# Two hybrid-attention transformer blocks with MLPs, embedding gate and final norm

A Trainium2 kernel in Tile, and a series of changes to it. Each change is traced through the code, then its result is given.

Weights stream in by `nc.sync` DMAs through a five-slot `raw` tag and are split into high and low F32R slabs, so each product is three TensorE matmuls in `mm3`. `linear` and `deep` walk the output tiles of most projections, accumulating in four PSUM banks of tag `mm`. Each finished bank is handed to an evacuation generator, and `side.evac()` advances the waiting generators by one step per `period`. Attention heads, normalisers and other side tasks are generators as well, stepped by `side.tick()` or through `side.first` and using the four PSUM banks of tag `at`. Semaphores derived from the tiles' reads and writes order the engines, while the order in which the generators are stepped fixes which write stands before which read.

## The inputs

The reference program's inputs, by name, type and shape:

~~~text
x: float32 [1, 256, 1024]
meta_tokens: float32 [16, 1024]
norm_gains: float32 [1, 4, 1024]
w_in: float32 [1, 1024, 5128]
b_forget: float32 [1, 8]
w_o_fox: float32 [1, 512, 1024]
w_o_sb: float32 [1, 512, 1024]
w_out: float32 [1, 1024, 1024]
w_up: float32 [1, 1024, 5632]
conv_w: float32 [1, 3, 5632]
conv_b: float32 [1, 5632]
w_down: float32 [1, 2816, 1024]
p_2: float32 [1, 1, 256, 256]
g_mix_2: float32 [1, 1024]
w_in_2: float32 [1, 1024, 8192]
lam_q1_2: float32 [1, 64]
lam_k1_2: float32 [1, 64]
lam_q2_2: float32 [1, 64]
lam_k2_2: float32 [1, 64]
g_diff_sub_2: float32 [1, 128]
g_ret_sub_2: float32 [1, 4, 256]
w_branch_diff_2: float32 [1, 1024, 1024]
w_branch_ret_2: float32 [1, 1024, 1024]
w_out_2: float32 [1, 1024, 1024]
g_mlp_2: float32 [1, 1024]
w_ff1_2: float32 [1, 1024, 4096]
w_ff2_2: float32 [1, 4096, 1024]
g_ple_2: float32 [1, 1024]
w_ple_gate_2: float32 [1, 1024, 1024]
w_ple_2: float32 [1, 256, 1024]
g_final_2: float32 [1024]
~~~

## The kernel

This version passes the check below. Parts that the changes do not touch are left out, as marked.

~~~python
from contextlib import ExitStack
import numpy as np
import concourse.bass as bass
import concourse.bass_isa as bass_isa
import concourse.tile as tile
from concourse import mybir
from concourse._compat import with_exitstack
F32 = mybir.dt.float32
F32R = mybir.dt.float32r
BF16 = mybir.dt.bfloat16
AF = mybir.ActivationFunctionType
ALU = mybir.AluOpType
AX = mybir.AxisListType
PSUM = bass.MemoryType.PSUM
P = 128
D = 1024
KD = D // P
L1 = 272
T0 = 14
NQ = L1 - T0
N2 = 256
FF1 = 2816
# ... lines 23 to 25 left out
EPS = 1e-6
NEG = -1.0e30
BIG = 2.0 ** 120
LAM_INIT = 0.2
SLAB = 8 * 264
SIGMOID = "sigmoid_and_others"
EXP_LN = "natural_log_exp_and_others"
AHEAD = 2
RAW = 5
WARM = 10
TOK1 = ((0, 128), (128, 128), (256, 16))
TOKQ = ((0, 86), (86, 86), (172, 86))
TOK2 = ((0, 128), (128, 128))
def f32(ap):
    return ap.bitcast(F32)
class Weights:
    def __init__(self, nc, raw, hi, lo, plan):
        self.nc, self.rawp, self.hip, self.lop = nc, raw, hi, lo
        self.plan = plan
        self.raw, self.parts = {}, {}
        self.loaded = 0
        self.units = 0
        self.todo = []
        self.at = 0
        self.share = self.lows = 0
    def load(self, upto):
        while self.loaded < min(upto, 2 * len(self.plan)):
            i, half = divmod(self.loaded, 2)
            src, nk, ncol = self.plan[i]
            k0, k1 = (nk // 2, nk) if half else (0, nk // 2)
            t = self.rawp.tile([P, SLAB // 2], F32, tag="raw", name="raw")
            v = t[:, :(k1 - k0) * ncol].rearrange("p (k c) -> p k c", k=k1 - k0)
            self.nc.sync.dma_start(v, src[k0 * P:k1 * P, :].rearrange("(k p) c -> p k c", p=P))
            self.raw[self.loaded] = t
            self.loaded += 1
    def split_unit(self):
# ... lines 62 to 65 left out
        if half == 0:
            self.parts[i] = (self.hip.tile([P, SLAB], F32R, tag="whi", name="whi"),
                             self.lop.tile([P, SLAB], F32R, tag="wlo", name="wlo"))
# ... lines 69 to 76 left out
    def finish(self):
        for lo, w, hi in self.todo:
            self.lows += 1
            eng = self.nc.gpsimd if self.share and self.lows % self.share == 0 else self.nc.vector
            eng.tensor_tensor(lo, w, f32(hi), ALU.subtract)
        self.todo = []
        self.load(self.units + RAW)
    def start(self, n=None):
        lead = self.units - 2 * self.at
        for _ in range(min(2 * AHEAD - lead, n or (2 if lead < 2 else 1))):
            self.split_unit()
    def pump(self, n=None):
        self.start(n)
        self.finish()
    def next(self):
        i = self.at
        while self.units < 2 * (i + 1):
            self.split_unit()
            self.finish()
        self.at = i + 1
        _, nk, ncol = self.plan[i]
        hi, lo = self.parts.pop(i)
        return (hi[:, :nk * ncol].rearrange("p (k c) -> p k c", k=nk),
                lo[:, :nk * ncol].rearrange("p (k c) -> p k c", k=nk))
class Side:
    def __init__(self):
        self.evacs, self.first = [], []
        self.active, self.queue = [], []
        self.clock = 0
        self.due = 0
    def add(self, gen, gap=2.0):
        self.queue.append((gen, gap))
    @staticmethod
    def step(gens):
        keep = []
        for g in gens:
            try:
                next(g)
                keep.append(g)
            except StopIteration:
                pass
        return keep
    def evac(self):
        self.first = self.step(self.first)
        keep = []
        for stage, g in sorted(self.evacs, key=lambda e: e[0]):
            if self.step([g]):
                keep.append((stage + 1, g))
        self.evacs = keep
    def tick(self):
        self.clock += 1
        self.active = self.step(self.active)
        if self.queue and self.clock >= self.due:
            g, gap = self.queue.pop(0)
            self.due = max(self.due + gap, self.clock + gap - 0.75)
            self.active += self.step([g])
    def flush(self):
        while self.evacs:
            self.evac()
    def drain(self):
        while self.queue or self.active:
            self.tick()
# ... lines 139 to 143 left out
):
    nc = tc.nc
    ctx.enter_context(tc.manual_schedule())
    cp = ctx.enter_context(tc.tile_pool(name="const", bufs=1))
    up = ctx.enter_context(tc.tile_pool(name="act", bufs=1))
    rawp = ctx.enter_context(tc.tile_pool(name="rawp", bufs=RAW))
    hip = ctx.enter_context(tc.tile_pool(name="hip", bufs=3))
    lop = ctx.enter_context(tc.tile_pool(name="lop", bufs=3))
    tp = ctx.enter_context(tc.tile_pool(name="tmp", bufs=2))
    sp = ctx.enter_context(tc.tile_pool(name="small", bufs=2))
    mmp = ctx.enter_context(tc.tile_pool(name="mm", bufs=4, space=PSUM))
    atp = ctx.enter_context(tc.tile_pool(name="at", bufs=4, space=PSUM))
    V, A, T, G = nc.vector, nc.scalar, nc.tensor, nc.gpsimd
    w_in, w_in_2 = w_in[0], w_in_2[0]
    plan = []
    def cols(w, c0, n, k0=0, nk=KD):
        plan.append((w[k0 * P:(k0 + nk) * P, c0:c0 + n], nk, n))
    def all_cols(w, c0, width, step=256, nk=KD):
        for c in range(c0, c0 + width, step):
            cols(w, c, step, 0, nk)
# ... lines 164 to 197 left out
    def unit(tag, dtype=F32, shape=(P, KD, N2)):
        return up.tile(list(shape), dtype, tag=tag, name=tag)
    tab = cp.tile([P, 256], F32, name="tab")
# ... lines 201 to 203 left out
    gc = cp.tile([P, 256], F32, name="gc")
# ... lines 205 to 229 left out
    dist = cp.tile([P, 384], F32, name="dist")
    G.dma_start(dist, table[:, 1092:1476])
    bf = cp.tile([8, 1], F32, name="bf")
    G.dma_start(bf, b_forget.rearrange("a h -> h a"))
    lamv = cp.tile([1, 4, 64], F32, name="lamv")
    for i, ap in enumerate((lam_q1, lam_q2, lam_k1, lam_k2)):
        G.dma_start(lamv[:, i, :], ap)
    ones = cp.tile([P, P], F32, name="ones")
    nones = cp.tile([P, P], F32, name="nones")
    ss0 = cp.tile([P, 3], F32, name="ss0")
    epsc = cp.tile([P, 1], F32, name="epsc")
    ccol = cp.tile([P, 3, 8], F32, name="ccol")
    identb = cp.tile([P, P], BF16, name="identb")
    maskb = cp.tile([P, 2, 418], BF16, name="maskb")
# ... lines 244 to 250 left out
    def bank(pool, tag):
        return pool.tile([P, 512], F32, tag=tag, name=tag)
    def at():
        return bank(atp, "at")
    def mm():
        return bank(mmp, "mm")
    def mul(o, a, b):
        V.tensor_tensor(o, a, b, ALU.mult)
    def add(o, a, b):
        V.tensor_tensor(o, a, b, ALU.add)
    def stt(o, a, s, b, op0=ALU.mult, op1=ALU.mult):
        V.scalar_tensor_tensor(out=o, in0=a, scalar=s, in1=b, op0=op0, op1=op1)
    def split(hi, lo, src):
        A.activation(hi, src, AF.Copy)
        V.tensor_tensor(lo, src, f32(hi), ALU.subtract)
    def split_gain(hi, lo, src, g):
        A.activation(hi, src, AF.Identity, scale=g)
        stt(lo, src, g, f32(hi), ALU.mult, ALU.subtract)
    def mm3(ps, sh, sl, mh, ml, first, last, part=None):
        if part != 1:
            T.matmul(ps, sh, mh, start=first, stop=False)
            T.matmul(ps, sl, mh, start=False, stop=False)
        if part != 0:
            T.matmul(ps, sh, ml, start=False, stop=last)
    def feat_tile(ps, W, c, m, X, k, kx, s0, n, first, last, part=None):
        mm3(ps[:m, :n], W[0][:, k, c:c + m], W[1][:, k, c:c + m],
            X[0](kx)[:, s0:s0 + n], X[1](kx)[:, s0:s0 + n], first, last, part)
    def chunks(hi, lo):
        return (lambda k: hi[:, k, :]), (lambda k: lo[:, k, :])
    def rstd_narrow(ss, rows, c, invn, cap=False):
        y0 = sp.tile([P, 16], F32, tag="ny", name="ny")[:rows, :c]
        t = sp.tile([P, 16], F32, tag="nt", name="nt")[:rows, :c]
        y = sp.tile([P, 16], F32, tag="nr", name="nr")[:rows, :c]
        hv = sp.tile([P, 16], F32, tag="nh", name="nh")[:rows, :c]
        if cap:
            v = sp.tile([P, 16], F32, tag="nv", name="nv")[:rows, :c]
            keep = sp.tile([P, 16], F32, tag="nk", name="nk")[:rows, :c]
            V.tensor_scalar(out=keep, in0=ss, scalar1=BIG, scalar2=None, op0=ALU.is_lt)
            V.tensor_scalar(out=v, in0=ss, scalar1=BIG, scalar2=invn, op0=ALU.min, op1=ALU.mult)
            V.tensor_scalar(out=v, in0=v, scalar1=EPS, scalar2=None, op0=ALU.add)
            low = sp.tile([P, 16], F32, tag="nl", name="nl")[:rows, :c]
            V.tensor_scalar(out=low, in0=v, scalar1=2.0 ** 60, scalar2=None, op0=ALU.is_le)
            stt(keep, low, 2.0 ** -32, keep, ALU.max, ALU.mult)
            stt(v, low, 2.0 ** -64, v, ALU.max, ALU.mult)
            A.activation(y0, v, AF.Ln)
            V.tensor_scalar(out=hv, in0=v, scalar1=-0.5, scalar2=None, op0=ALU.mult)
        else:
            A.activation(y0, ss, AF.Ln, bias=epsc[:rows, 0:1], scale=invn)
            V.tensor_scalar(out=hv, in0=ss, scalar1=-0.5 * invn, scalar2=-0.5 * EPS, op0=ALU.mult,
                            op1=ALU.add)
        A.activation(y0, y0, AF.Exp, scale=-0.5)
        if c <= 3:
            for i in range(c):
                stt(t[:, i:i + 1], y0[:, i:i + 1], y0[:, i:i + 1], hv[:, i:i + 1])
        else:
            mul(t, y0, y0)
            mul(t, t, hv)
        stt(y, t, 1.5, y0, ALU.add, ALU.mult)
        if cap:
            mul(y, y, keep)
        return y
    class Sums:
        def __init__(self, toks, count=KD, new=None, acc=False, early=False):
            self.toks, self.left, self.ps, self.new = toks, count, None, new or at
            self.acc, self.early, self.held = acc, early, None
        def tile(self, n):
            if self.acc and self.held is None:
                self.held = tp_tile("acc", n)
                return self.held
            return tp_tile("sq", n)
        def columns(self, sq):
            first = self.ps is None
            if first:
                self.ps = self.new()
            for i, (t0, n) in enumerate(self.toks):
                T.matmul(self.ps[:n, i:i + 1], sq[:, t0:t0 + n], ones[:, 0:1],
                         start=first and i == 0, stop=self.left == 0, skip_group_check=True)
        def add(self, sq):
            self.left -= 1
            if self.acc and self.left:
                if sq is not self.held:
                    add(self.held, self.held, sq)
                if self.left == 1 and self.early:
                    self.columns(self.held)
                return
            if self.acc and not self.early:
                self.columns(self.held)
            self.columns(sq)
        def rstd(self, invn=1.0 / D):
            rows = max(n for _, n in self.toks)
            n = len(self.toks)
            return rstd_narrow(self.ps[:rows, :n], rows, n, invn)
    def bcast(ps, y, toks):
        for i, (t0, n) in enumerate(toks):
            T.matmul(ps[:, t0:t0 + n], y[0:n, i:i + 1].to_broadcast([n, P]), ident[0:n, 0:n],
                     start=True, stop=True)
    def tp_tile(tag, n):
        if tag == "acc":
            return tp.tile([P, NQ], F32, tag="acc", name="acc", bufs=2)[:, :n]
        if n <= L1:
            return tp.tile([P, L1], F32, tag="s", name=tag, bufs=8)[:, :n]
        return tp.tile([P, 418], F32, tag="b", name=tag, bufs=7)[:, :n]
    def period(gen=None, finish=True):
        ws.start()
        side.evac()
        if gen is not None:
            side.evacs.append((0, gen))
        side.tick()
        if finish:
            ws.finish()
    def feat_tiles(slabs, X, s0, n):
        for _ in range(slabs):
            W = ws.next()
            for c in range(0, W[0].shape[2] - W[0].shape[2] % P, P):
                yield lambda ps, k, nk, part=None, W=W, c=c: feat_tile(
                    ps, W, c, P, X, k, k, s0, n, k == 0, k == nk - 1, part)
    def token_tiles(slabs, X):
        for _ in range(slabs):
            W = ws.next()
            for t in range(2):
                yield lambda ps, k, nk, W=W, ts=slice(t * P, (t + 1) * P): mm3(
                    ps[:, 0:256], X[0](k)[:, ts], X[1](k)[:, ts], W[0][:, k, :], W[1][:, k, :],
                    k == 0, k == nk - 1)
    def linear(tiles, nk, evac, wave=0, make=None, sums=None, after=None, settle=9, hold=0):
        j = 0
        if wave:
            for _ in range(settle):
                if side.evacs:
                    side.evac()
            got = [next(tiles) for _ in range(wave)]
            pss = [mm() for _ in got]
            sqs = []
            for k in range(nk):
                if make is not None:
                    sqs.append(make(k))
                for part in ((0, 1) if make is not None else (None,)):
                    for ps, f in zip(pss, got):
                        f(ps, k, nk, part)
                if sums is not None and k:
                    sums.add(sqs[k - 1])
                if k == nk - 2:
                    side.flush()
            if sums is not None:
                sums.add(sqs[nk - 1])
            if after is not None:
                side.first = side.step([after])
            for ps in pss:
                side.evacs.append((0, evac(ps, j)))
                side.tick()
                if after is None:
                    ws.pump()
                j += 1
        for f in tiles:
            ps = mm()
            for k in range(nk):
                f(ps, k, nk)
                if k == 4 and side.first:
                    side.first = side.step(side.first)
            period(evac(ps, j), j + 1 != hold)
            j += 1
    def deep(groups, kall, X, n, evac, hold=False):
        side.flush()
        for g in range(groups):
            pss = [mm(), mm()]
            for k0 in range(0, kall, 8):
                W = ws.next()
                nk = min(8, kall - k0)
                for t in range(2):
                    for k in range(nk):
                        feat_tile(pss[t], W, t * P, P, X, k, k0 + k, 0, n,
                                  k0 + k == 0, k0 + k == kall - 1)
                    last = k0 + nk == kall
                    period(evac(pss[t], 2 * g + t) if last else None,
                           not hold or not last or 2 * g + t + 1 < 2 * groups)
    R = cp.tile([P, KD, NQ], F32, name="R")
    xh = unit("xh", F32R, (P, KD, L1))
    xl = unit("xl", F32R, (P, KD, L1))
    X1 = chunks(xh, xl)
    zb = cp.tile([P, 512], BF16, name="zb")
    V.memset(zb, 0.0)
    ps = mm()
    for _ in range(WARM):
        T.matmul(ps, zb[:, 0:P], zb, start=True, stop=True)
# ... lines 434 to 441 left out
    def head_transpose(k):
        ps = at()
        ks = slice(k * P, (k + 1) * P)
        T.transpose(ps[:, 0:128], htok[:, 0, ks], ident)
        T.transpose(ps[:, 128:256], htok[:, 1, ks], ident)
        T.transpose(ps[:, 256:272], htok2[0:16, ks], ident[0:16, 0:16])
        return ps
    heads = {}
    junk = unit("u3", shape=(P, 2, D))
    def sumsq(o, src, acc):
        V.tensor_tensor_reduce(out=o, in0=src, in1=src, op0=ALU.mult, op1=ALU.add, scale=1.0,
                               scalar=0.0, accum_out=acc)
    sumsq(junk[0:16, 1], htok2[0:16, :], ss0[0:16, 2:3])
    def head_high(k):
        A.activation(xh[:, k, :], heads[k][:, 0:L1], AF.Identity, scale=gc[:, k:k + 1])
# ... lines 457 to 474 left out
    rb = up.tile([P, L1], F32, tag="rbA", name="rb")
    rb8 = up.tile([P, NQ], F32, tag="rbB", name="rb8")
    def first_stats():
        y = rstd_narrow(ss0, P, 3, 1.0 / D)
        yield
        ps = at()
        bcast(ps, y, TOK1)
        A.activation(rb, ps[:, :L1], AF.Copy)
        A.activation(rb8, ps[:, T0:L1], AF.Copy, scale=0.125)
    def set_up():
        A.activation(maskb.rearrange("p a c -> p (a c)"), mask32, AF.Copy)
        A.activation(identb, ident, AF.Copy)
        ps = at()
        T.transpose(ps[:, 32:73], grow[0:41, 1, :], ident[0:41, 0:41])
        T.transpose(ps[:, 73:161], grow[0:88, 2, :], ident[0:88, 0:88])
        T.transpose(ps[:, 161:249], grow[0:88, 3, :], ident[0:88, 0:88])
        A.activation(gc[:, 32:249], ps[:, 32:249], AF.Copy)
        V.tensor_scalar(out=gc[:, 40:41], in0=gc[:, 40:41], scalar1=1.0 - LAM_INIT, scalar2=None,
                        op0=ALU.mult)
        yield
    nlam = cp.tile([P, 1], F32, name="nlam")
    def lam_task():
        t = sp.tile([1, 2, 64], F32, tag="lt", name="lt")
        s = sp.tile([1, 4], F32, tag="ls", name="ls")
        mul(t, lamv[:, 0:2, :], lamv[:, 2:4, :])
        V.tensor_reduce(out=s[:, 0:2], in_=t, axis=AX.X, op=ALU.add)
        A.activation(s[:, 0:2], s[:, 0:2], AF.Exp)
        V.tensor_tensor(s[:, 2:3], s[:, 1:2], s[:, 0:1], ALU.subtract)
        V.tensor_scalar(out=s[:, 3:4], in0=s[:, 2:3], scalar1=-LAM_INIT, scalar2=None, op0=ALU.add)
        yield
        ps = at()
        T.matmul(ps[:, 0:1], ones[0:1, :], s[0:1, 3:4], start=True, stop=True)
        V.tensor_copy(nlam, ps[:, 0:1])
    G_MIX, G_DIFF, G_RET, G_MLP, G_PLE, G_FIN = 32, 40, 41, 49, 57, 65
    CW, CB = (73, 117, 161), 205
    def g1(i):
        return gc[:, i:i + 1]
    u4 = unit("u4", shape=(P, KD, L1))
# ... lines 513 to 553 left out
    def ev_k(k):
        def go(ps, c):
            mul(k[:, c, :], ps[:, :L1], rb)
            yield
        return go
    def ev_q(q, task, gap):
        def go(ps, c):
            mul(q[:, c, :], ps[:, :NQ], rb8)
            side.add(task(2 * c), gap)
            side.add(task(2 * c + 1), gap)
            yield
        return go
    def scores(S, m, k, q, c, r):
        T.matmul(S[:, 0:418], identb, maskb[:, m, :], start=True, stop=False, skip_group_check=True)
        k, q = k[r:r + 64, c, :], q[r:r + 64, c, :]
        T.matmul(S[:, 0:258], k[:, 0:128], q, start=False, stop=False, skip_group_check=True)
        T.matmul(S[:, 258:402], k[:, 128:256], q[:, 114:258], start=False, stop=False,
                 skip_group_check=True)
        T.matmul(S[0:16, 402:418], k[:, 256:272], q[:, 242:258], start=False, stop=True,
                 skip_group_check=True)
    pair = {}
    def fox(h):
        c, r = h // 2, 64 * (h % 2)
        S = at()
# ... lines 578 to 612 left out
    def sbk(h):
        c, r = h // 2, 64 * (h % 2)
        S = at()
# ... lines 616 to 643 left out
    def va_phase():
        W = None
        for i in range(2):
            units = ws.units
            W = W2 = None
            if i == 0:
# ... lines 650 to 652 left out
                for k in range(KD):
                    head_make(k)
                    if k == 0:
                        W = ws.next()
# ... lines 657 to 665 left out
            else:
                W = ws.next()
# ... lines 668 to 675 left out
        period(ev_f(ps))
    def at_offset(evac, j0):
        return lambda ps, j: evac(ps, j + j0)
    va_phase()
# ... lines 680 to 684 left out
    linear(feat_tiles(2, X1, 0, L1), KD, ev_k(kb))
    linear(feat_tiles(2, X1, T0, NQ), KD, ev_q(qb, sbk, 1.5))
    linear(feat_tiles(2, X1, 0, L1), KD, lambda ps, c: ev_v(ps, c, False))
    ga = unit("u0", shape=(P, KD, NQ))
    gb = unit("u1", shape=(P, KD, NQ))
    def ev_gate(ps, j):
        mul((ga if j < 8 else gb)[:, j % 8, :], ps[:, :NQ], rbq)
        yield
    linear(feat_tiles(8, X1, T0, NQ), KD, ev_gate)
    side.flush()
    side.drain()
    A.activation(ga, ga, AF.Sigmoid)
    A.activation(gb, gb, AF.Sigmoid)
    A.preload_act_table_set(EXP_LN)
    def ev_fox(ps, j):
        mul(ga[:, j, :], ps[:, :NQ], ga[:, j, :])
        yield
    xh = unit("xh", F32R, (P, KD, L1))
    xl = unit("xl", F32R, (P, KD, L1))
    X1 = chunks(xh, xl)
    def ev_mix(ps, j):
        t = tp_tile("t", NQ)
        mul(t, ps[:, :NQ], gb[:, j, :])
        add(t, t, ga[:, j, :])
        A.activation(xh[:, j, 0:NQ], t, AF.Copy)
        yield
        V.tensor_tensor(xl[:, j, 0:NQ], t, f32(xh[:, j, 0:NQ]), ALU.subtract)
    OB = (lambda k: Oh[:, 4 + k, :]), (lambda k: Ol[:, 4 + k, :])
    linear(feat_tiles(2, chunks(Oh, Ol), 0, NQ), 4, ev_fox)
    linear(feat_tiles(2, OB, 0, NQ), 4, ev_mix)
    ptok = unit("u4", shape=(P, 2, 256))
    G.dma_start(ptok, p_2[0, 0].rearrange("(t p) c -> p t c", p=P))
    pwr = unit("u0", shape=(P, 2, D))
    G.dma_start(pwr, w_ple[0].rearrange("(k p) c -> p k c", p=P))
    pwh, pwl = unit("u1", F32R, (P, 2, 768)), unit("u2", F32R, (P, 2, 768))
    pw = unit("u6", F32R, (P, 8, N2))
    ph, pl = pw[:, 0:2, :], pw[:, 2:4, :]
    raw = unit("u7", shape=(P, KD, NQ))
    def ev_raw(n, sums):
        def go(ps, j):
            sq = sums.tile(n)
            A.activation(sq, ps[:, :n], AF.Square)
            A.activation(raw[:, j, 0:n], ps[:, :n], AF.Copy)
            yield
            sums.add(sq)
        return go
    def p_prep():
        for k in range(2):
            ps = at()
            for t in range(2):
                T.transpose(ps[:, t * P:(t + 1) * P], ptok[:, t, k * P:(k + 1) * P], ident)
            yield
            split(ph[:, k, :], pl[:, k, :], ps[:, 0:N2])
        yield
        for k in range(2):
            split(pwh[:, k, :], pwl[:, k, :], pwr[:, k, 0:768])
            yield
        split(pw[:, 4:6, :], pw[:, 6:8, :], pwr[:, :, 768:1024])
    side.add(p_prep())
    sm = Sums(TOKQ, acc=True, early=True)
    linear(feat_tiles(4, X1, 0, NQ), KD, ev_raw(NQ, sm), wave=3, hold=KD)
    side.drain()
    ple = unit("ple")
    def residual(sums, toks, off, n, gout, gnext, fill):
        side.evac()
        fill(0)
        side.flush()
        y = sums.rstd()
        ws.finish()
        fill(1)
        pb = at()
        bcast(pb, y, toks)
        fill(2)
        hi = unit("xh", F32R, (P, KD, L1))
        lo = unit("xl", F32R, (P, KD, L1))
        sqs = {}
        def res(k):
            return R[:, k, off:off + n]
        def normed(k, eng):
            t = tp_tile("t", n)
            stt(t, raw[:, k, 0:n], g1(gout + k), pb[:, :n])
            eng.tensor_tensor(res(k), res(k), t, ALU.add)
        def high(k):
            A.activation(hi[:, k, 0:n], res(k), AF.Identity, scale=g1(gnext + k))
            sqs[k] = tp_tile("sq", n)
            A.activation(sqs[k], res(k), AF.Square)
        def make(k):
            if k == 0:
                normed(0, V)
                normed(1, G)
                high(0)
            if k + 2 < KD:
                normed(k + 2, G)
            if k + 1 < KD:
                high(k + 1)
            stt(lo[:, k, 0:n], res(k), g1(gnext + k), f32(hi[:, k, 0:n]), ALU.mult, ALU.subtract)
            if k in (2, 4):
                ws.start(1)
            if k in (3, 5):
                ws.finish()
            if k in (0, 1, 5, 6):
                fill(3)
            return sqs[k]
        return chunks(hi, lo), make
    def next_rstd(sums, n, dst, box, table=None):
        y = box["y"] = sums.rstd()
        if table is not None:
            A.preload_act_table_set(table)
        yield
        ps = at()
        bcast(ps, y, sums.toks)
        for d, s in dst:
            A.activation(d, ps[:, :n], AF.Copy, scale=s)
    def ple_filler(W, j0, pairs):
        X = chunks(ph, pl)
        todo = list(range(j0, j0 + 2 * sum(pairs), 2))
        held = []
        def fill(stage):
            if stage == 3:
                if held:
                    j, ps = held.pop(0)
                    A.activation(ple[:, j:j + 2, :].rearrange("p a c -> p (a c)"), ps, AF.Copy)
                return
            for _ in range(pairs[stage]):
                j = todo.pop(0)
                ps = at() if len(held) < 2 else mm()
                for i in range(2):
                    for k in range(2):
                        feat_tile(ps[:, i * N2:(i + 1) * N2], W, (j - j0 + i) * P, P, X, k, k, 0, N2,
                                  k == 0, k == 1)
                held.append((j, ps))
        return fill
    box = {}
    X2, make = residual(sm, TOKQ, 0, NQ, 8, 16, ple_filler((pwh, pwl), 0, (1, 1, 1)))
    fh = [unit(f"u{i}", F32R) for i in range(3)]
    fl = [unit(f"u{i + 3}", F32R) for i in range(3)]
    rb2 = up.tile([P, NQ], F32, tag="rbC", name="rb2")
    conv = {}
    def ev_conv(ps, j):
        g, i = divmod(j, 2)
        val = g % 2
        f = 2 * (g // 2) + i
        ch = f + KF1 * val
        ur = tp_tile("ur", NQ)
        mul(ur, ps[:, :NQ], rb2)
        t = tp.tile([P, 418], F32, tag="b", name="cv", bufs=7)[:, :N2]
        A.activation(t, ur[:, 2:258], AF.Identity, bias=g1(CB + ch), scale=g1(CW[2] + ch))
        yield
        stt(t, ur[:, 1:257], g1(CW[1] + ch), t, ALU.mult, ALU.add)
        stt(t, ur[:, 0:256], g1(CW[0] + ch), t, ALU.mult, ALU.add)
        if not val:
            A.activation(t, t, AF.Gelu_apprx_tanh)
            conv[f] = t
            return
        yield
        mul(t, t, conv.pop(f))
        A.activation(fh[f // 8][:, f % 8, :], t, AF.Copy)
        yield
        V.tensor_tensor(fl[f // 8][:, f % 8, :], t, f32(fh[f // 8][:, f % 8, :]), ALU.subtract)
    s1 = Sums(TOKQ)
    ws.share = 4
    linear(feat_tiles(KF1, X2, 0, NQ), KD, ev_conv, wave=3, make=make, sums=s1,
           after=next_rstd(s1, NQ, [(rb2, 1.0)], box))
    ws.share = 0
    raw = unit("u7", shape=(P, KD, NQ))
    sf = Sums(TOK2, acc=True, early=True)
    deep(4, KF1, (lambda k: fh[k // 8][:, k % 8, :], lambda k: fl[k // 8][:, k % 8, :]), N2,
         ev_raw(N2, sf), hold=True)
    A.preload_act_table_set(EXP_LN)
    X3, make = residual(sf, TOK2, 2, N2, 24, G_MIX, ple_filler(
        (pw[:, 4:6, :], pw[:, 6:8, :]), 6, (0, 1, 0)))
    Rx = R[:, :, 2:258]
    rb3 = up.tile([P, N2], F32, tag="rbA", name="rb3")
    rbn = up.tile([P, N2], F32, tag="rbB", name="rbn")
    rbk = up.tile([P, N2], F32, tag="rbC", name="rbk")
    q2 = unit("u0")
    k2 = unit("u1")
    va = unit("u2", shape=(P, 2, D))
    u3 = unit("u3")
    qr, kr = u3[:, 0:4, :], u3[:, 4:8, :]
    vr = unit("u4", shape=(P, 2, D))
    yr = unit("u7")
    ya = None
    def ev_to(dst, scale, j0=0, task=None):
        def go(ps, j):
            mul(dst[:, j0 + j, :], ps[:, :N2], scale)
            if task is not None:
                side.add(task(j0 + j), 3.0)
            yield
        return go
    def ev_tokens(dst):
        def go(ps, j):
            c, t = divmod(j, 2)
            A.activation(dst[:, t, c * 256:(c + 1) * 256], ps[:, 0:256], AF.Identity,
                         scale=r3[:, t:t + 1])
            yield
        return go
    ssd = cp.tile([P, 16], F32, name="ssd")
    ssr = cp.tile([P, 8], F32, name="ssr")
    def diff(h):
        al = tp_tile("al", 384)
        A.activation(al, dist, AF.Copy, scale=float(2.0 ** -(h + 1)))
        S = [at(), at()]
        for c in range(2):
# ... lines 889 to 893 left out
        st = sp.tile([P, 8], F32, tag="st", name="st")
        for c in range(2):
            for t, (a, b) in enumerate(((0, 128), (128, 384))):
                i = 2 * c + t
                V.tensor_tensor_reduce(out=nl[c][:, a:b], in0=S[c][:, a:b], in1=al[:, a:b],
                                       op0=ALU.add, op1=ALU.min, scale=1.0, scalar=3.0e38,
                                       accum_out=st[:, i:i + 1])
                A.activation(nl[c][:, a:b], nl[c][:, a:b], AF.Exp, bias=st[:, i:i + 1], scale=-1.0,
                             accum_out=st[:, 4 + i:5 + i])
        yield
        rs = sp.tile([P, 4], F32, tag="rs", name="rs")
        V.reciprocal(rs, st[:, 4:8])
        V.tensor_scalar(out=rs[:, 2:4], in0=rs[:, 2:4], scalar1=nlam, scalar2=None, op0=ALU.mult)
        for t, (a, b) in enumerate(((0, 128), (128, 384))):
            V.tensor_scalar(out=nl[1][:, a:b], in0=nl[1][:, a:b], scalar1=rs[:, 2 + t:3 + t],
                            scalar2=None, op0=ALU.mult)
            stt(nl[0][:, a:b], nl[0][:, a:b], rs[:, t:t + 1], nl[1][:, a:b], ALU.mult, ALU.add)
        pt = at()
        for i in range(3):
            T.transpose(pt[:, i * P:(i + 1) * P], nl[0][:, i * P:(i + 1) * P], ident)
        yield
        aT = tp_tile("aT", 384)
# ... lines 916 to 932 left out
    def diff_norm():
        y = rstd_narrow(ssd, P, 16, 2.0, cap=True)
        yield
        for h in range(8):
            ps = at()
            bcast(ps, y[:, 2 * h:2 * h + 2], TOK2)
            yield
            t = tp_tile("t", N2)
            stt(t, ya[:, h, :], g1(G_DIFF), ps[:, 0:N2])
            split(yah[:, h, :], yal[:, h, :], t)
# ... lines 943 to 964 left out
    def ret(h):
        dec = tp_tile("dec", 384)
        G.dma_start(dec, table[:, 1476 + 384 * h:1860 + 384 * h])
        S = at()
# ... lines 969 to 987 left out
        s = Sums(TOK2, 2)
        s.add(sq[0])
        s.add(sq[1])
        yield
        V.tensor_copy(ssr[:, 2 * h:2 * h + 2], s.ps[:, 0:2])
    sx = Sums(TOK2)
    def ev_qk(ps, j):
        return ev_to(q2 if j < 2 else k2, rbn if j < 2 else rb3)(ps, j % 2)
    linear(feat_tiles(2, X3, 0, N2), KD, ev_qk, wave=3, make=make, sums=sx,
           after=next_rstd(sx, N2, [(rbn, -0.125), (rb3, 1.0), (rbk, 128.0 ** -0.5)], box))
    r3 = cp.tile([P, 2], F32, name="r3")
    V.tensor_copy(r3, box["y"])
    linear(token_tiles(4, X3), KD, ev_tokens(va))
    side.flush()
    ya = unit("u5")
    side.add(diff(0), 3.0)
    side.add(diff(1), 3.0)
    for j in (2, 4, 6):
        linear(feat_tiles(1, X3, 0, N2), KD, ev_to(q2, rbn, j))
        linear(feat_tiles(1, X3, 0, N2), KD, ev_to(k2, rb3, j, diff))
    linear(feat_tiles(2, X3, 0, N2), KD, ev_to(qr, rb3))
    linear(feat_tiles(2, X3, 0, N2), KD, ev_to(kr, rbk))
    linear(token_tiles(4, X3), KD, ev_tokens(vr))
    side.flush()
    for h in range(4):
        side.add(ret(h))
    gr = unit("u6")
    linear(feat_tiles(4, X3, 0, N2), KD, ev_to(gr, rb3))
    yah = unit("u0", F32R)
    yal = unit("u1", F32R)
    gate_a = unit("u2")
    side.add(diff_norm(), 1.0)
    yrh = unit("u3", F32R)
    linear(feat_tiles(4, X3, 0, N2), KD, ev_to(gate_a, rb3))
    side.flush()
    side.drain()
    yrl = unit("u5", F32R)
    side.add(ret_norm(), 1.0)
    gate_r = unit("u4")
    linear(feat_tiles(4, X3, 0, N2), KD, ev_to(gate_r, rb3))
    side.flush()
    def ev_brd(ps, j):
        mul(gate_a[:, j, :], ps[:, :N2], gate_a[:, j, :])
        yield
    linear(feat_tiles(4, chunks(yah, yal), 0, N2), KD, ev_brd)
    side.drain()
    A.activation(gate_r, gate_r, AF.Sigmoid)
    A.preload_act_table_set(EXP_LN)
    mh = unit("xh", F32R, (P, KD, L1))
    ml = unit("xl", F32R, (P, KD, L1))
    def ev_brr(ps, j):
        t = tp_tile("t", NQ)[:, :N2]
        mul(t, ps[:, :N2], gate_r[:, j, :])
        add(t, t, gate_a[:, j, :])
        A.activation(mh[:, j, 0:N2], t, AF.Copy)
        yield
        V.tensor_tensor(ml[:, j, 0:N2], t, f32(mh[:, j, 0:N2]), ALU.subtract)
    linear(feat_tiles(4, chunks(yrh, yrl), 0, N2), KD, ev_brr)
    side.flush()
    xh = unit("u3", F32R)
    xl = unit("u5", F32R)
    def ev_x(hi, lo, scale, gain, sums):
        def go(ps, j):
            r = Rx[:, j, :]
            if scale is None:
                add(r, ps[:, :N2], r)
            else:
                t = tp_tile("t", N2)
                mul(t, ps[:, :N2], scale)
                add(r, r, t)
            A.activation(hi[:, j, :], r, AF.Identity, scale=g1(gain + j))
            sq = sums.tile(N2)
            A.activation(sq, r, AF.Square)
            yield
            stt(lo[:, j, :], r, g1(gain + j), f32(hi[:, j, :]), ALU.mult, ALU.subtract)
            sums.add(sq)
        return go
    s2 = Sums(TOK2, acc=True)
    linear(feat_tiles(4, chunks(mh, ml), 0, N2), KD, ev_x(xh, xl, None, G_MLP, s2), wave=3)
    gh = [unit(f"u{i}", F32R) for i in (0, 1, 2, 4)]
    gl = [unit(f"u{i}", F32R) for i in (6, 7)]
    rbs = up.tile([P, N2], F32, tag="rbA", name="rbs")
    def ev_ff1(ps, j):
        t = tp_tile("t", NQ)[:, :N2]
        A.activation(t, ps[:, :N2], AF.Relu)
        hi, lo = gh[j // 8][:, j % 8, :], gl[j // 8][:, j % 8, :]
        mul(t, t, t)
        A.activation(hi, t, AF.Copy)
        yield
        V.tensor_tensor(lo, t, f32(hi), ALU.subtract)
    side.evac()
    gl += [unit(t, F32R, (P, KD, L1))[:, :, 0:N2] for t in ("xh", "xl")]
    linear(feat_tiles(16, chunks(xh, xl), 0, N2), KD, ev_ff1, wave=3, settle=0)
    side.flush()
    def square_rb():
        yield from next_rstd(s2, N2, [(rbs, 1.0)], box)
        mul(rbs, rbs, rbs)
    side.add(square_rb())
    xh2 = unit("u3", F32R)
    xl2 = unit("u5", F32R)
    s3 = Sums(TOK2, acc=True)
    deep(4, KF2, (lambda k: gh[k // 8][:, k % 8, :], lambda k: gl[k // 8][:, k % 8, :]), N2,
         ev_x(xh2, xl2, rbs, G_PLE, s3))
    side.evac()
    rb5 = up.tile([P, N2], F32, tag="rbB", name="rb5")
    yo = unit("u0", shape=(P, 2, D))
    ob = []
    def ev_ple_gate(ps, j):
        t = tp_tile("t", NQ)[:, :N2]
        r = Rx[:, j, :]
        mul(t, ps[:, :N2], rb5)
        A.activation(t, t, AF.Sigmoid)
        yield
        mul(t, t, ple[:, j, :])
        add(r, r, t)
        A.activation(t, r, AF.Identity, scale=g1(G_FIN + j))
        sq = s4.tile(N2)
        A.activation(sq, r, AF.Square)
        if j == 7:
            A.preload_act_table_set(EXP_LN)
        yield
        s4.add(sq)
        if j % 4 == 0:
            ob.extend([at(), at()])
        for i in range(2):
            o = ob[2 * (j // 4) + i]
            T.transpose(o[:, (j % 4) * P:(j % 4 + 1) * P], t[:, i * P:(i + 1) * P], ident)
    s4 = Sums(TOK2, KD, mm, True)
    linear(feat_tiles(4, chunks(xh2, xl2), 0, N2), KD, ev_ple_gate, wave=3, settle=0,
           after=next_rstd(s3, N2, [(rb5, 1.0)], box, SIGMOID))
    side.flush()
    y = s4.rstd()
    for i in range(2):
        A.activation(yo[:, i, 0:512], ob[i], AF.Identity, scale=y[:, i:i + 1])
        V.tensor_scalar(out=yo[:, i, 512:1024], in0=ob[2 + i], scalar1=y[:, i:i + 1], scalar2=None,
                        op0=ALU.mult)
        nc.sync.dma_start(out[0, i * P:(i + 1) * P, :], yo[:, i, :])
def _table():
    p = np.arange(P, dtype=np.float64)[:, None]
    t = np.zeros((P, 3012), np.float64)
    t[:, 0:128] = np.eye(P)
    t[:, 128:256] = -(p >= np.arange(P)[None, :]).astype(np.float64)
    q = np.concatenate([np.arange(T0, L1), np.arange(128, L1), np.arange(256, L1)])[None, :]
    s = p + np.concatenate([np.zeros(258), np.full(144, 128.0), np.full(16, 256.0)])[None, :]
    t[:, 256:674] = np.where((s <= q) & (s < L1), 0.0, NEG)
    t[:, 674:1092] = np.where((s < q) & (s < L1), 0.0, NEG)
    d = np.concatenate([p - np.arange(128)[None, :], p + 128 - np.arange(256)[None, :]], axis=1)
    t[:, 1092:1476] = np.where(d >= 0, d, -NEG)
    for h in range(4):
        lg = np.log(1.0 - 2.0 ** (-5.0 - h))
        r = np.concatenate([np.arange(256)[None, :] - p, np.arange(128)[None, :] - p], axis=1)
        t[:, 1476 + 384 * h:1860 + 384 * h] = np.where(r >= 0, np.exp(lg * np.maximum(r, 0)), 0.0)
    return t.astype(np.float32)
_INS = ['x', 'meta_tokens', 'norm_gains', 'w_in', 'b_forget', 'w_o_fox', 'w_o_sb', 'w_out', 'w_up',
# ... lines 1142 to 1144 left out
_OUTS = [((1, 256, 1024), 'float32')]
def kernel(**inputs):
# ... lines 1147 to 1153 left out
    for name in _INS:
        a = np.ascontiguousarray(inputs[name])
        arrays[f"in_{name}_dram"] = a
        args.append(nc.dram_tensor(f"in_{name}_dram", a.shape, _mybir.dt.from_np(a.dtype), kind="ExternalInput").ap())
    for i, (shape, dtype) in enumerate(_OUTS):
        dt = _mybir.dt.from_np(np.dtype(dtype))
        args.append(nc.dram_tensor(f"out_{i}_dram", shape, dt, kind="ExternalOutput").ap())
# ... lines 1161 to 1165 left out
~~~

## The check

Each version is built for the chip and then run in the instruction-level simulator with its race detector on. The run must end, and the outputs must be finite and agree with the reference within bounds. A version can fail by a data race (a PSUM bank conflict among them), a semaphore race, a deadlock, NaN or inf, wrong values, a read of memory that it has not written, or a refusal by the build. The simulator fills memory that was never written with NaN and refuses most reads of bytes that still belong to an earlier tile. Tile gives a tile its slot at its first write; tiles of one tag take their slots in the order in which the code first writes them, while other ready work may be reordered; a deadlock over slots is found when the kernel is built.

## Change 1, to the kernel above

This one passes the check and is taken as given; a later change starts from it.

~~~diff
--- before.py
+++ after.py
@@ -1046,7 +1046,7 @@
     side.flush()
     xh = unit("u3", F32R)
     xl = unit("u5", F32R)
-    def ev_x(hi, lo, scale, gain, sums):
+    def ev_x(hi, lo, scale, gain, sums, turn=None):
         def go(ps, j):
             r = Rx[:, j, :]
             if scale is None:
@@ -1060,6 +1060,8 @@
             A.activation(sq, r, AF.Square)
             yield
             stt(lo[:, j, :], r, g1(gain + j), f32(hi[:, j, :]), ALU.mult, ALU.subtract)
+            if turn is not None:
+                turn(j, r)
             sums.add(sq)
         return go
     s2 = Sums(TOK2, acc=True)
~~~

## Change 2, on top of change 1

~~~diff
--- before.py
+++ after.py
@@ -368,9 +368,9 @@
         for _ in range(slabs):
             W = ws.next()
             for t in range(2):
-                yield lambda ps, k, nk, W=W, ts=slice(t * P, (t + 1) * P): mm3(
+                yield lambda ps, k, nk, part=None, W=W, ts=slice(t * P, (t + 1) * P): mm3(
                     ps[:, 0:256], X[0](k)[:, ts], X[1](k)[:, ts], W[0][:, k, :], W[1][:, k, :],
-                    k == 0, k == nk - 1)
+                    k == 0, k == nk - 1, part)
     def linear(tiles, nk, evac, wave=0, make=None, sums=None, after=None, settle=9, hold=0):
         j = 0
         if wave:
@@ -744,7 +744,7 @@
     sm = Sums(TOKQ, acc=True, early=True)
     linear(feat_tiles(4, X1, 0, NQ), KD, ev_raw(NQ, sm), wave=3, hold=KD)
     side.drain()
-    ple = unit("ple")
+    ple = unit("ple", shape=(P, 2, D))
     def residual(sums, toks, off, n, gout, gnext, fill):
         side.evac()
         fill(0)
@@ -795,27 +795,29 @@
         bcast(ps, y, sums.toks)
         for d, s in dst:
             A.activation(d, ps[:, :n], AF.Copy, scale=s)
-    def ple_filler(W, j0, pairs):
-        X = chunks(ph, pl)
-        todo = list(range(j0, j0 + 2 * sum(pairs), 2))
+    def ple_filler(W, w0, stages):
         held = []
         def fill(stage):
             if stage == 3:
                 if held:
-                    j, ps = held.pop(0)
-                    A.activation(ple[:, j:j + 2, :].rearrange("p a c -> p (a c)"), ps, AF.Copy)
+                    dst, src = held.pop(0)
+                    A.activation(dst, src, AF.Copy)
                 return
-            for _ in range(pairs[stage]):
-                j = todo.pop(0)
+            for toks, c0, n in stages[stage]:
                 ps = at() if len(held) < 2 else mm()
-                for i in range(2):
+                for i, t in enumerate(toks):
+                    ts = slice(t * P, (t + 1) * P)
                     for k in range(2):
-                        feat_tile(ps[:, i * N2:(i + 1) * N2], W, (j - j0 + i) * P, P, X, k, k, 0, N2,
-                                  k == 0, k == 1)
-                held.append((j, ps))
+                        mm3(ps[:, i * n:(i + 1) * n], ph[:, k, ts], pl[:, k, ts],
+                            W[0][:, k, c0 - w0:c0 - w0 + n], W[1][:, k, c0 - w0:c0 - w0 + n],
+                            k == 0, k == 1)
+                m = len(toks)
+                held.append((ple[:, toks[0]:toks[0] + m, c0:c0 + n],
+                             ps[:, 0:m * n].rearrange("p (a c) -> p a c", a=m)))
         return fill
     box = {}
-    X2, make = residual(sm, TOKQ, 0, NQ, 8, 16, ple_filler((pwh, pwl), 0, (1, 1, 1)))
+    X2, make = residual(sm, TOKQ, 0, NQ, 8, 16, ple_filler(
+        (pwh, pwl), 0, ([((0, 1), 512, 256)], [((0,), 0, 512)], [((1,), 0, 512)])))
     fh = [unit(f"u{i}", F32R) for i in range(3)]
     fl = [unit(f"u{i + 3}", F32R) for i in range(3)]
     rb2 = up.tile([P, NQ], F32, tag="rbC", name="rb2")
@@ -852,7 +854,7 @@
          ev_raw(N2, sf), hold=True)
     A.preload_act_table_set(EXP_LN)
     X3, make = residual(sf, TOK2, 2, N2, 24, G_MIX, ple_filler(
-        (pw[:, 4:6, :], pw[:, 6:8, :]), 6, (0, 1, 0)))
+        (pw[:, 4:6, :], pw[:, 6:8, :]), 768, ([], [((0, 1), 768, 256)], [])))
     Rx = R[:, :, 2:258]
     rb3 = up.tile([P, N2], F32, tag="rbA", name="rb3")
     rbn = up.tile([P, N2], F32, tag="rbB", name="rbn")
@@ -1087,43 +1089,50 @@
     side.add(square_rb())
     xh2 = unit("u3", F32R)
     xl2 = unit("u5", F32R)
-    s3 = Sums(TOK2, acc=True)
+    ob = []
+    def turn(j, r):
+        if j == 0:
+            ob.extend([at() for _ in range(4)])
+        for t in range(2):
+            T.transpose(ob[2 * t + j // 4][:, (j % 4) * P:(j % 4 + 1) * P], r[:, t * P:(t + 1) * P],
+                        ident)
+    s3 = Sums(TOK2, KD, mm, True)
     deep(4, KF2, (lambda k: gh[k // 8][:, k % 8, :], lambda k: gl[k // 8][:, k % 8, :]), N2,
-         ev_x(xh2, xl2, rbs, G_PLE, s3))
+         ev_x(xh2, xl2, rbs, G_PLE, s3, turn))
     side.evac()
-    rb5 = up.tile([P, N2], F32, tag="rbB", name="rb5")
-    yo = unit("u0", shape=(P, 2, D))
-    ob = []
+    gfin = unit("u0", shape=(P, D))
+    G.dma_start(gfin, g_final[None, :].to_broadcast([P, D]))
+    yo = unit("u1", shape=(P, 2, D))
+    ssp = cp.tile([P, 8], F32, name="ssp")
+    def gate_rstd():
+        box["y"] = s3.rstd()
+        A.preload_act_table_set(SIGMOID)
+        yield
     def ev_ple_gate(ps, j):
-        t = tp_tile("t", NQ)[:, :N2]
-        r = Rx[:, j, :]
-        mul(t, ps[:, :N2], rb5)
-        A.activation(t, t, AF.Sigmoid)
-        yield
-        mul(t, t, ple[:, j, :])
-        add(r, r, t)
-        A.activation(t, r, AF.Identity, scale=g1(G_FIN + j))
-        sq = s4.tile(N2)
-        A.activation(sq, r, AF.Square)
+        c, t = divmod(j, 2)
+        cs = slice(c * 256, (c + 1) * 256)
+        g = tp_tile("t", N2)
+        A.activation(g, ps[:, :N2], AF.Sigmoid, scale=box["y"][:, t:t + 1])
         if j == 7:
             A.preload_act_table_set(EXP_LN)
-        yield
-        s4.add(sq)
-        if j % 4 == 0:
-            ob.extend([at(), at()])
-        for i in range(2):
-            o = ob[2 * (j // 4) + i]
-            T.transpose(o[:, (j % 4) * P:(j % 4 + 1) * P], t[:, i * P:(i + 1) * P], ident)
-    s4 = Sums(TOK2, KD, mm, True)
-    linear(feat_tiles(4, chunks(xh2, xl2), 0, N2), KD, ev_ple_gate, wave=3, settle=0,
-           after=next_rstd(s3, N2, [(rb5, 1.0)], box, SIGMOID))
+        mul(g, g, ple[:, t, cs])
+        add(g, ob[2 * t + c // 2][:, (c % 2) * 256:(c % 2 + 1) * 256], g)
+        sq = tp_tile("sq", N2)
+        A.activation(sq, g, AF.Square, accum_out=ssp[:, 4 * t + c:4 * t + c + 1])
+        mul(yo[:, t, cs], g, gfin[:, cs])
+        yield
+    linear(token_tiles(4, chunks(xh2, xl2)), KD, ev_ple_gate, wave=3, settle=0, after=gate_rstd())
     side.flush()
-    y = s4.rstd()
-    for i in range(2):
-        A.activation(yo[:, i, 0:512], ob[i], AF.Identity, scale=y[:, i:i + 1])
-        V.tensor_scalar(out=yo[:, i, 512:1024], in0=ob[2 + i], scalar1=y[:, i:i + 1], scalar2=None,
-                        op0=ALU.mult)
-        nc.sync.dma_start(out[0, i * P:(i + 1) * P, :], yo[:, i, :])
+    ss = sp.tile([P, 2], F32, tag="sf", name="sf")
+    V.tensor_reduce(out=ss, in_=ssp.rearrange("p (t c) -> p t c", t=2), axis=AX.X, op=ALU.add)
+    y = rstd_narrow(ss, P, 2, 1.0 / D)
+    for t in range(2):
+        rows = slice(t * P, (t + 1) * P)
+        A.activation(yo[:, t, 0:512], yo[:, t, 0:512], AF.Copy, scale=y[:, t:t + 1])
+        A.dma_start(out[0, rows, 0:512], yo[:, t, 0:512])
+        V.tensor_scalar(out=yo[:, t, 512:1024], in0=yo[:, t, 512:1024], scalar1=y[:, t:t + 1],
+                        scalar2=None, op0=ALU.mult)
+        nc.sync.dma_start(out[0, rows, 512:1024], yo[:, t, 512:1024])
 def _table():
     p = np.arange(P, dtype=np.float64)[:, None]
     t = np.zeros((P, 3012), np.float64)
~~~

The change makes the final gate stage token-major, with `ple` stored by token, the residual transposed into `ob` during the last `deep`, and normalisation applied on rows. Two things are to be checked: whether the four `ob` banks can stay held in tag `at` until their last read without blocking another `at()` tile, and whether `ple_filler` writes every part of `ple` that `ev_ple_gate` reads.

Tag `at` has four banks, and `turn` makes four `at()` tiles at `j == 0`, two of them first written there and the other two at `j == 4`. The tiles before them are `s2.ps` and the `bcast` bank of `square_rb`, whose two steps fall in the first two ticks of `deep`. A group there has four slabs and eight periods, so the first `ev_x` generator is appended in period 7 and reaches `turn` in period 9. `s3` now draws from `mm`, and neither `gate_rstd`, `ev_ple_gate` nor the final code calls `at()`. No `at` tile is first written after `ob`, so holding it blocks nothing. In `mm`, the wave's three banks and `s3.ps` make four, and `s3.rstd()` reads the last before a fifth is written.

The first filler covers columns 512:768 of both token blocks, then 0:512 of block 0 and of block 1; the second covers 768:1024 of both. `fill(3)` is called four times per residual, against three and one held banks. Together they fill the 2 × 1024 columns that `ple[:, t, cs]` reads. The widest product is 512 fp32 columns, one bank in the Trainium skill's PSUM page.

Verdict: it passes the check.

Result: the version passed the check.

## Change 3, on top of change 2

~~~diff
--- before.py
+++ after.py
@@ -1099,27 +1099,37 @@
     s3 = Sums(TOK2, KD, mm, True)
     deep(4, KF2, (lambda k: gh[k // 8][:, k % 8, :], lambda k: gl[k // 8][:, k % 8, :]), N2,
          ev_x(xh2, xl2, rbs, G_PLE, s3, turn))
-    side.evac()
     gfin = unit("u0", shape=(P, D))
     G.dma_start(gfin, g_final[None, :].to_broadcast([P, D]))
     yo = unit("u1", shape=(P, 2, D))
     ssp = cp.tile([P, 8], F32, name="ssp")
+    ny = cp.tile([P, 2], F32, name="ny")
     def gate_rstd():
-        box["y"] = s3.rstd()
-        A.preload_act_table_set(SIGMOID)
+        y = s3.rstd()
+        V.tensor_scalar(out=ny, in0=y, scalar1=-1.0, scalar2=None, op0=ALU.mult)
         yield
     def ev_ple_gate(ps, j):
         c, t = divmod(j, 2)
         cs = slice(c * 256, (c + 1) * 256)
         g = tp_tile("t", N2)
-        A.activation(g, ps[:, :N2], AF.Sigmoid, scale=box["y"][:, t:t + 1])
-        if j == 7:
-            A.preload_act_table_set(EXP_LN)
+        A.activation(g, ps[:, :N2], AF.Exp, scale=ny[:, t:t + 1])
+        V.tensor_scalar(out=g, in0=g, scalar1=BIG, scalar2=1.0, op0=ALU.min, op1=ALU.add)
+        V.reciprocal(g, g)
         mul(g, g, ple[:, t, cs])
         add(g, ob[2 * t + c // 2][:, (c % 2) * 256:(c % 2 + 1) * 256], g)
         sq = tp_tile("sq", N2)
         A.activation(sq, g, AF.Square, accum_out=ssp[:, 4 * t + c:4 * t + c + 1])
         mul(yo[:, t, cs], g, gfin[:, cs])
+        if c == 3:
+            ss = sp.tile([P, 1], F32, tag="sf", name="sf")
+            V.tensor_reduce(out=ss, in_=ssp[:, 4 * t:4 * t + 4], axis=AX.X, op=ALU.add)
+            y = rstd_narrow(ss, P, 1, 1.0 / D)
+            rows = slice(t * P, (t + 1) * P)
+            A.activation(yo[:, t, 0:512], yo[:, t, 0:512], AF.Copy, scale=y)
+            nc.sync.dma_start(out[0, rows, 0:512], yo[:, t, 0:512])
+            V.tensor_scalar(out=yo[:, t, 512:1024], in0=yo[:, t, 512:1024], scalar1=y, scalar2=None,
+                            op0=ALU.mult)
+            A.dma_start(out[0, rows, 512:1024], yo[:, t, 512:1024])
         yield
     linear(token_tiles(4, chunks(xh2, xl2)), KD, ev_ple_gate, wave=3, settle=0, after=gate_rstd())
     side.flush()
~~~

The change computes the gate's sigmoid from `AF.Exp` and a reciprocal, scales and stores each token block inside `ev_ple_gate`, and drops the `side.evac()` after `deep`. Two things are to be checked: whether each chunk of `xl2` is written before the matmuls of the last `linear` read it, and whether `yo` is scaled by the row `y` exactly once before the final store to `out`.

`period` calls `side.evac()` before it appends a new generator. The last two periods of `deep` append `j` = 6 and then `j` = 7; the second of them runs `j` = 6 only to its `yield`. After `deep`, `stt(lo[:, j, :], ...)` is still owed for chunk 6, and all of `j` = 7. The last `linear` has `settle=0`, so nothing is stepped before its wave, and its `side.flush()` stands after the matmuls of `k == nk - 2`, which is `k` = 6. There `mm3` reads `X[1](6)`, chunk 6 of `xl2`.

`xl2` shares tag `u5` with the earlier `xl`. Chunks 0 to 5 are written; the bytes of chunk 6 still belong to `xl`, so the simulator refuses the read. A chip would multiply stale values.

For `yo`, `ev_ple_gate` scales and stores each block at `c == 3`, yet the code after `side.flush()` remains, reduces the same `ssp`, scales `yo` by `y` again and stores over `out`. That second fault lies behind every matmul of this `linear`, so the refused read comes first.

Verdict: it reads memory that it has not written, or goes out of bounds.

Result: the version read memory that it had not written, or went out of bounds.

~~~text
RuntimeError: Attempt to read data for sbuf tensor u5_9808 (id: 973) accessed memory that's potentially conflicting with
  - u5_8386 (line 199, id: 842)
~~~

## Change 4, on top of change 2

~~~diff
--- before.py
+++ after.py
@@ -371,7 +371,7 @@
                 yield lambda ps, k, nk, part=None, W=W, ts=slice(t * P, (t + 1) * P): mm3(
                     ps[:, 0:256], X[0](k)[:, ts], X[1](k)[:, ts], W[0][:, k, :], W[1][:, k, :],
                     k == 0, k == nk - 1, part)
-    def linear(tiles, nk, evac, wave=0, make=None, sums=None, after=None, settle=9, hold=0):
+    def linear(tiles, nk, evac, wave=0, make=None, sums=None, after=None, settle=9, hold=0, pump=(2, 4)):
         j = 0
         if wave:
             for _ in range(settle):
@@ -1115,12 +1115,13 @@
         A.activation(g, ps[:, :N2], AF.Sigmoid, scale=box["y"][:, t:t + 1])
         if j == 7:
             A.preload_act_table_set(EXP_LN)
+        yield
         mul(g, g, ple[:, t, cs])
         add(g, ob[2 * t + c // 2][:, (c % 2) * 256:(c % 2 + 1) * 256], g)
+        yield
         sq = tp_tile("sq", N2)
         A.activation(sq, g, AF.Square, accum_out=ssp[:, 4 * t + c:4 * t + c + 1])
         mul(yo[:, t, cs], g, gfin[:, cs])
-        yield
     linear(token_tiles(4, chunks(xh2, xl2)), KD, ev_ple_gate, wave=3, settle=0, after=gate_rstd())
     side.flush()
     ss = sp.tile([P, 2], F32, tag="sf", name="sf")
@@ -1129,7 +1130,7 @@
     for t in range(2):
         rows = slice(t * P, (t + 1) * P)
         A.activation(yo[:, t, 0:512], yo[:, t, 0:512], AF.Copy, scale=y[:, t:t + 1])
-        A.dma_start(out[0, rows, 0:512], yo[:, t, 0:512])
+        G.dma_start(out[0, rows, 0:512], yo[:, t, 0:512])
         V.tensor_scalar(out=yo[:, t, 512:1024], in0=yo[:, t, 512:1024], scalar1=y[:, t:t + 1],
                         scalar2=None, op0=ALU.mult)
         nc.sync.dma_start(out[0, rows, 512:1024], yo[:, t, 512:1024])
~~~

The change splits `ev_ple_gate` into three steps with two yields, issues the first output store from `G`, and gives `linear` an unread `pump` parameter. Two things are to be checked: whether the `g` and `sq` tiles alive across the steps fit the eight slots of tag `s` in first-write order, and whether all of `ssp` and `yo` is written before the code after `side.flush()` reads it.

`g` and `sq` are 256 columns wide, so `tp_tile` puts both in tag `s`, eight slots. The period of `j` = 3 writes `g` of tiles 0, 1 and 2, the next writes `g` of 3, and the third writes `g` of 4. `evac` sorts by stage, so that third period then takes tiles 0, 1 and 2 through their last step, writing one `sq` each. From the first write of `g` 0 to its last read, `mul(yo[:, t, cs], g, gfin[:, cs])`, six tiles of the tag are written. The longest span is that of `g` 4, from the fifth tile to the twelfth: eight. No first write needs a slot whose last read stands behind it.

After the last period, tiles 5, 6 and 7 owe one, two and three steps. `side.flush()` loops until `evacs` is empty, so three more `evac` calls finish them. With `c, t = divmod(j, 2)`, the eight tiles fill eight distinct `ssp` columns and eight 256-column blocks, all of `yo`. `V.tensor_reduce` and both stores are coded after that; the store from `G` follows its scaling through the tracked `yo` dependency.

Verdict: it passes the check.

Result: the version passed the check.
